# A change to a kernel

A Trainium2 kernel in raw Bass. Each change is traced through the code before it is run; then its result is given, and at the end why.

## The inputs

From the reference program:

~~~python
D_MODEL = 1024
BATCH = 1
SEQ = 2048
DEPTH = 1
MEM_LEN = 256
GLA_HEADS = 4
GLA_DK = D_MODEL // 16
GLA_DV = D_MODEL // 8
GLA_KW = GLA_HEADS * GLA_DK
GLA_WIDTH = GLA_HEADS * GLA_DV
GLA_GATE_RANK = 16
GLA_TAU = 16.0
GLA_CHUNK = 64
CONV_CH = D_MODEL // 4
CONV_WIDTH = 3
XA_HEADS = 4
XA_DH = D_MODEL // 16
XA_WIDTH = XA_HEADS * XA_DH
MIX_WIDTH = GLA_WIDTH + CONV_CH + XA_WIDTH
IN_SIZES = (GLA_KW, GLA_KW, GLA_WIDTH, GLA_WIDTH, GLA_GATE_RANK,
            CONV_CH, CONV_CH, CONV_CH, XA_WIDTH)
IN_COLS = sum(IN_SIZES)
D_FF = 4 * D_MODEL
LN_EPS = 1e-5
RMS_EPS = 1e-6
kernel_name = "hybrid_gla_shortconv_memxattn_deepnorm"
_drawn_inputs = setup_inputs
def setup_inputs(seed: int = 0) -> dict:
    key = jax.random.key(seed)
    ks = jax.random.split(key, 20)
    f32 = jnp.float32
    beta = (8.0 * DEPTH) ** -0.25
    def nrm(k, shape, scale):
        return jax.random.normal(k, shape, f32) * scale
    L = DEPTH
    return {
        "x": jax.random.normal(ks[0], (BATCH, SEQ, D_MODEL), f32),
        "mem": jax.random.normal(ks[1], (BATCH, MEM_LEN, D_MODEL), f32),
        "w_in": nrm(ks[2], (L, D_MODEL, IN_COLS), D_MODEL ** -0.5),
        "w_gate_up": nrm(ks[3], (L, GLA_GATE_RANK, GLA_KW), GLA_GATE_RANK ** -0.5),
        "b_gate": nrm(ks[4], (L, GLA_KW), 0.1),
        "conv_w": nrm(ks[5], (L, CONV_WIDTH, CONV_CH), CONV_WIDTH ** -0.5),
        "gla_norm_g": 1.0 + nrm(ks[6], (L, GLA_DV), 0.02),
        "w_mem_kv": nrm(ks[7], (L, D_MODEL, 2 * XA_WIDTH), D_MODEL ** -0.5),
        "w_out": nrm(ks[8], (L, MIX_WIDTH, D_MODEL), beta * MIX_WIDTH ** -0.5),
        "ln1_g": 1.0 + nrm(ks[9], (L, D_MODEL), 0.02),
        "ln1_b": nrm(ks[10], (L, D_MODEL), 0.02),
        "w_ff1": nrm(ks[11], (L, D_MODEL, D_FF), D_MODEL ** -0.5),
        "w_ff2": nrm(ks[12], (L, D_FF, D_MODEL), beta * D_FF ** -0.5),
        "ln2_g": 1.0 + nrm(ks[13], (L, D_MODEL), 0.02),
        "ln2_b": nrm(ks[14], (L, D_MODEL), 0.02),
    }
def setup_inputs(seed=0):
    import zlib
    import numpy as np
    out = dict(_drawn_inputs(seed))
    spreads = {}
    factors = {'b_gate': 6.1,
     'gla_norm_g': 22.899,
     'ln1_g': 2.734,
     'ln1_b': 2.766,
     'ln2_g': 7.522,
     'ln2_b': 7.883,
     'mem': 3.957,
     'w_mem_kv': 3.886}
    for name, (base, spread) in spreads.items():
        noise = np.random.default_rng([zlib.crc32(name.encode()), seed]).standard_normal(out[name].shape)
        drawn = base * np.exp(spread * noise) if base else spread * noise
        out[name] = __import__('jax').numpy.asarray(drawn.astype(out[name].dtype))
    for name, factor in factors.items():
        out[name] = (out[name] * factor).astype(out[name].dtype)
    return out
~~~

## The kernel

This version passes the check below. Parts that the changes do not touch are left out, as marked.

~~~python
from contextlib import ExitStack
import concourse.bass as bass
from concourse import mybir
F32 = mybir.dt.float32
F32R = mybir.dt.float32r
U8 = mybir.dt.uint8
ALU = mybir.AluOpType
ACT = mybir.ActivationFunctionType
AX_X = mybir.AxisListType.X
P = 128
BLK = 512
CH = 128
NCH = BLK // CH
LEVELS = [1, 2, 4, 8, 16, 32, 64]
DK, DV, HEADS = 64, 128, 4
RANK = 16
LN_EPS, RMS_EPS = 1e-5, 1e-6
ALPHA = 2.0 ** 0.25
TAU = 16.0
RAW = 2
RING = 4
J_OUT_A, J_XQ, J_Q, J_OUT_B, J_K, J_C0, J_H0, J_V = 0, 4, 6, 8, 12, 14, 15, 16
J_B0, J_G0, J_G1, J_C1, J_H1, J_B1, J_G2, J_G3 = range(20, 28)
GATE_TILE = [J_G0, J_G1, J_G2, J_G3]
SC_XT, SC_XA, SC_GLA, SC_USES = 0, 4, 12, 20
OB_XA, OB_GLA, OB_USES = 0, 4, 12
AUX_LOW, AUX_GATE, AUX_GLA, AUX_PAIR, AUX_USES = 0, 1, 3, 7, 17
ACT_STEPS_FIRST, ACT_STEPS = 12, 24
DVE_STEPS_FIRST, DVE_STEPS = 88, 100
K_ORDER = [3, 0, 2, 1]
K_READY = [2, 5, 6, 8]
ROWS_USED_B = 34
Y_TILE = [6, 7, 4, 0, 1, 5, 2, 3]
class Shared:
    pass
def three_products(pe):
    def three(dst, a_hi, a_lo, b_hi, b_lo, first, last, onto=False):
        pe.matmul(dst, a_hi, b_lo, start=first, stop=False, skip_group_check=onto)
        pe.matmul(dst, a_lo, b_hi, start=False, stop=False, skip_group_check=onto)
        return pe.matmul(dst, a_hi, b_hi, start=False, stop=last, skip_group_check=onto)
    return three
def hybrid_layer(nc, x, mem, w_in, w_gate_up, b_gate, conv_w, gla_norm_g, w_mem_kv, w_out,
                 ln1_g, ln1_b, w_ff1, w_ff2, ln2_g, ln2_b, normed, out):
    S, D = x.shape[1], x.shape[2]
    KT = D // P
    NBLK = S // BLK
# ... lines 47 to 61 left out
    SLOT_COL = {J_Q: 0, J_Q + 1: 128, J_K: 256, J_K + 1: 384, J_XQ: COL_XQ, J_XQ + 1: COL_XQ + 128,
# ... lines 63 to 72 left out
    with ExitStack() as ctx:
        def sb(name, shape, dt=F32):
            return ctx.enter_context(nc.sbuf_tensor(name, shape, dt))
        def sem(name):
            return ctx.enter_context(nc.semaphore(name))
# ... lines 78 to 80 left out
        ident = sb("ident", [P, P])
# ... lines 82 to 93 left out
        with ExitStack() as expand:
            def expand_sb(name, shape, dt=F32):
                return expand.enter_context(nc.sbuf_tensor(name, shape, dt))
# ... lines 97 to 109 left out
            with ExitStack() as early:
                early.enter_context(nc.sbuf_tensor("x_lo_first", [P, 3, 7, 512], F32R))
# ... lines 112 to 116 left out
        with ExitStack() as contract:
            def contract_sb(name, shape, dt=F32):
                return contract.enter_context(nc.sbuf_tensor(name, shape, dt))
# ... lines 120 to 126 left out
        y_hi = sb("y_hi", [P, KT, BLK], F32R)
        y_lo = sb("y_lo", [P, KT, BLK], F32R)
        xT_hi = sb("xT_hi", [P, KT, BLK], F32R)
        xT_lo = sb("xT_lo", [P, KT, BLK], F32R)
        qT = sb("qT", [P, 2, BLK])
        kT = sb("kT", [P, 2, BLK])
        v_rows = sb("v_rows", [P, NCH, HEADS * DV])
        xqT = sb("xqT", [P, 2, BLK])
        u = sb("u", [P, 2, BLK + 2])
        gate = sb("gate", [P, 2, BLK])
        k_dec = sb("k_dec", [P, BLK])
        b_last = sb("b_last", [P, 2, NCH])
# ... lines 139 to 145 stand in the diff
        rr = sb("rr", [P, 2, BLK])
        gin = sb("gin", [P, 2, BLK])
        y_raw = sb("y_raw", [P, 2, BLK])
        xy_raw = sb("xy_raw", [P, 2, BLK])
        xp = sb("xp", [P, 4, M])
        xpT = sb("xpT", [P, 2, 4 * P])
        k_dec_rows = xp[:, 0:2, :].rearrange("p a (b n) -> p (a b) n", n=P)
        probs = xpT[:, 0, 0:2 * CH]
        mkT = sb("mkT", [P, 2, M])
        mv = sb("mv", [P, 2, 256])
        masks = sb("masks", [P, 6, 2 * 64], U8)
# ... lines 157 to 163 left out
        head_sum = few[:, 24:26]
# ... lines 165 to 171 left out
        sc_banks = ctx.enter_context(nc.psum_tensor("sc", [P, 2, 512], F32))
        sc = [sc_banks[:, i, :] for i in range(2)]
        ob = ctx.enter_context(nc.psum_tensor("ob", [P, 512], F32))
# ... lines 175 to 178 left out
        main_free = [sem(f"main_free{i}") for i in range(RING)]
        sc_done = [sem(f"sc_done{i}") for i in range(2)]
        sc_free = [sem(f"sc_free{i}") for i in range(2)]
        ob_done, ob_free = sem("ob_done"), sem("ob_free")
        aux_done, aux_free = sem("aux_done"), sem("aux_free")
        x_landed = [sem(f"x_landed{i}") for i in range(4)]
        res_landed = [sem(f"res_landed{i}") for i in range(4)]
        stored = [sem(f"stored{i}") for i in range(4)]
        mem_landed = [sem(f"mem_landed{i}") for i in range(2)]
        small_landed, const_done, const_step = sem("small_landed"), sem("const_done"), sem("const_step")
        xt_hi_done = sem("xt_hi_done")
        low_hi_done, low_split = sem("low_hi_done"), sem("low_split")
# ... lines 191 to 197 stand in the diff
        act_step, dve_step, xy_copied = sem("act_step"), sem("dve_step"), sem("xy_copied")
        ff.banks, ff.main_banks, ff.sc_banks = [sc[0], sc[1], ob, aux], main_banks, sc_banks
        ff.main, ff.xg_banks = main, [[sc[0], sc[1]], [ob, aux]]
        ff.col_landed = sem("col_landed")
        ff.x_piece_landed = [sem(f"x_piece_landed{i}") for i in range(2)]
        ff.xg_done, ff.x_evac, ff.x_sum = sem("xg_done"), sem("x_evac"), sem("x_sum")
        ff.x_hi_done, ff.x_lo_done = sem("x_hi_done"), sem("x_lo_done")
        ff.w1_landed = [sem(f"w1_landed{i}") for i in range(4)]
        ff.w_sum, ff.slot_used = sem("w_sum"), sem("slot_used")
        ff.sem, ff.raw, ff.w_hi, ff.w_lo, ff.ident, ff.eps_ln = sem, raw, w_hi, w_lo, ident, eps_ln
        ff.hi_done, ff.lo_done, ff.row_used = hi_done, lo_done, row_used
        ff.main_free, ff.main_done, ff.stored = main_free, main_done, stored
        ff.first_slot = 28 * NBLK + 4
        ff.h_dram = nc.dram_tensor("h_dram", (2, 7, 16, P, 512), F32, kind="Internal").ap()
        ff.t_dram = nc.dram_tensor("t_dram", (4, 16, P, 512), F32, kind="Internal").ap()
        ff.xop_dram = nc.dram_tensor("xop_dram", (P, 4, 7, 512), F32, kind="Internal").ap()
        block = ctx.enter_context(nc.Block())
        def mixer_blocks_over(eng):
            eng.wait_ge(lo_done, 28 * NBLK)
            eng.wait_ge(yhi_ready, 8 * NBLK)
            eng.wait_ge(y_ready, 8 * NBLK)
            eng.wait_ge(main_done, 28 * NBLK - 4)
            eng.wait_ge(aux_done, AUX_USES * NBLK)
        def slot_n(t, j):
            if isinstance(t, int) and t == 0 and j < 8:
                return j
            return 28 * t - 4 + j
        def turn(t, j):
            if isinstance(t, int) and t == 0 and j < 8:
                return j // 4
            return 7 * t - 1 + j // 4
        def raw_turn(t, j):
            if isinstance(t, int) and t == 0 and j < 8:
# ... lines 231 to 236 left out
        def level_view(tile, s):
            return tile.rearrange("p (n w) -> p n w", w=2 * s)
        class Steps:
            def __init__(self, eng, semaphore, base):
                self.eng, self.semaphore, self.base, self.count = eng, semaphore, base, 0
            def mark(self, ins):
                ins.then_inc(self.semaphore, 1)
                self.count += 1
            def settle(self):
                self.eng.wait_ge(self.semaphore, self.base + self.count)
        @block.sync
        def _(sp):
            def load(t, j, source):
# ... lines 250 to 252 left out
                dst = raw[:, j % RAW, :].rearrange("p (k n) -> p k n", k=shape[1])
                sp.dma_start(dst, source).then_inc(raw_landed[j % RAW], 16)
            for i in range(4):
                src = wkv_v[:, :, P * i:P * i + P] if i < 2 else wkv_v[:, 4 * (i - 2):4 * (i - 2) + 4, 256:512]
# ... lines 257 to 276 left out
        def _(pool):
            pool.memset(ident[:, :], 0.0).then_inc(const_step, 1)
            pool.dma_start(rows[:, 2, :], mem[0, 0:P, :]).then_inc(mem_landed[0], 16)
            pool.wait_ge(const_step, 1)
            pool.affine_select(out=ident[:, :], in_=ident[:, :], compare_op=ALU.not_equal, fill=1.0, base=0,
                               pattern=[[-1, P]], channel_multiplier=1).then_inc(const_done, 1)
# ... lines 283 to 287 left out
            pool.memset(eps_ln[:, :], LN_EPS).then_inc(const_done, 1)
            for dst, src in ((low_raw, win_v[:, :, COL_LOW:COL_LOW + RANK]),
# ... lines 290 to 293 left out
                with nc.allow_non_contiguous_dma(reason="a few short rows, once"):
                    pool.dma_start(dst, src).then_inc(small_landed, 16)
# ... lines 296 to 299 left out
            for dst, src in ((ff.g1_col, ln1_g), (ff.b1_col, ln1_b)):
                with nc.allow_non_contiguous_dma(reason="one value a partition, once"):
                    pool.dma_start(dst[:, :], src[0].rearrange("(k p) -> p k", p=P)).then_inc(ff.col_landed, 16)
            pool.memset(mask_f, 1.0).then_inc(const_step, 1)
            for m in range(2):
                pool.wait_ge(sc_done[0], m + 1)
                pool.wait_ge(sc_done[1], m + 1)
                pool.dma_start(rows[:, 2 + m, :], x_rows[P * (2 + m):P * (3 + m), :]).then_inc(x_landed[2 + m], 16)
            pool.wait_ge(const_step, 2)
            for l, s in enumerate(LEVELS[:6]):
# ... lines 310 to 313 left out
            for l, s in enumerate(LEVELS[:6]):
# ... lines 315 to 318 left out
            pool.tensor_copy(masks[:, :, 0:64], mask_f)
            pool.tensor_copy(masks[:, :, 64:128], mask_f).then_inc(const_done, 1)
            def load_rows(t, j, landed):
                pool.nop(nofuse=True)
                pool.dma_start(rows[:, j, :], x_rows[bass.ds(BLK * t + P * j, P), :]).then_inc(landed[j], 16)
            def transposed(t, j):
                pool.wait_ge(sc_done[0], SC_USES * t + 2 + SC_XT + j + 1)
                pool.wait_ge(sc_done[1], SC_USES * t + 2 + SC_XT + j + 1)
            def store_normed(t, j):
# ... lines 328 to 350 stand in the diff
                pool.nop(nofuse=True)
                pool.tensor_tensor(y_lo[:, Y_TILE[i], :], src, y_hi[:, Y_TILE[i], :].bitcast(F32), ALU.subtract
                                   ).then_inc(y_ready, 1)
# ... lines 354 to 370 stand in the diff
                    store_normed(t, j)
# ... lines 372 to 378 stand in the diff
                mixer_block(t, t + 1, x_landed)
            mixer_block(NBLK - 1, NBLK - 1, res_landed)
            mixer_blocks_over(pool)
            for j in range(4):
                pool.wait_ge(stored[j], 32)
            for q in range(8):
                if q >= 2:
# ... lines 386 to 392 left out
        def _(pe):
            three = three_products(pe)
            def transposes(u_sc, j):
                for b in range(2):
                    pe.wait_ge(sc_free[b], u_sc)
                    for k in range(4):
                        src = rows[:, j, P * (4 * b + k):P * (4 * b + k) + P]
                        ins = pe.transpose(sc[b][:, P * k:P * k + P], src, ident[:, :])
                    ins.then_inc(sc_done[b], 1)
            def column_quarter(t, j, q):
                if q == 0:
                    pe.wait_ge(lo_done, slot_n(t, j) + 1)
                    pe.wait_ge(main_free[j % 4], turn(t, j))
# ... lines 406 to 415 left out
            def row_piece(t, j0, i, c, a_hi, a_lo, kt0):
# ... lines 417 to 419 left out
                if i == 0:
                    pe.wait_ge(main_free[c], turn(t, j0))
                hi = w_hi[:, j % RING, :].rearrange("p (k n) -> p k n", k=2)
                lo = w_lo[:, j % RING, :].rearrange("p (k n) -> p k n", k=2)
                tok = slice(P * c, P * c + P)
                for k in range(2):
                    ins = three(main[c][:, :], a_hi[:, kt0 + k, tok], a_lo[:, kt0 + k, tok], hi[:, k, :],
# ... lines 427 to 429 left out
                elif c == 3:
                    ins.then_inc(row_used, 1)
            def output_piece(t, j0, i, c):
                if j0 == J_OUT_A and c == 0:
                    pe.wait_ge(y_ready, 8 * (t - 1) + K_READY[i])
                row_piece(t, j0, i, c, y_hi, y_lo, 2 * K_ORDER[i])
            def aux_turn(t, use):
                pe.wait_ge(aux_free, AUX_USES * t + use)
            def transpose_k(t, hp):
                pe.wait_ge(prep_ready, 2 * t + hp + 1)
                aux_turn(t, AUX_GLA + AUX_PAIR * hp)
                for c in range(NCH):
                    ins = pe.transpose(aux[:, P * c:P * c + P], k_dec[:, CH * c:CH * c + CH], ident[:, :])
                ins.then_inc(aux_done, 1)
            def score(t, hp, c):
# ... lines 445 to 451 stand in the diff
                    if l == 0:
                        k_side = kT[:, hp, tok]
                    elif l < 6:
                        k_side = k_lev[:, l - 1, tok]
# ... lines 456 to 463 stand in the diff
                          ).then_inc(sc_done[1], 1)
            def attend(t, hp, c):
                tok = slice(CH * c, CH * c + CH)
                for e in range(2):
                    pe.wait_ge(sc_free[e], SC_USES * t + 2 + SC_GLA + 4 * hp + c + 1)
                pe.wait_ge(ob_free, OB_USES * t + OB_GLA + 4 * hp + c)
                aux_turn(t, AUX_GLA + AUX_PAIR * hp + 1 + c)
                if hp == 0:
                    pe.wait_ge(main_free[c], turn(t, J_V) + 1)
                for e in range(2):
                    vh = v_rows[:, c, DV * (2 * hp + e):DV * (2 * hp + e) + DV]
                    pe.matmul(ob[:, DV * e:DV * e + CH], vh, probs[:, CH * e:CH * e + CH], start=True, stop=False)
                    ins = pe.matmul(ob[:, DV * e:DV * e + CH], state[:, hp, e, :], q_dec[:, tok],
                                    start=False, stop=True)
                ins.then_inc(ob_done, 1)
                ins = pe.matmul(aux[:, 0:2 * DV], k_dec_rows[:, c, :], v_rows[:, c, 2 * DV * hp:2 * DV * hp + 2 * DV],
                                start=True, stop=True)
                ins.then_inc(aux_done, 1)
            def mean_square(t, hp, e):
                aux_turn(t, AUX_GLA + AUX_PAIR * hp + 5 + e)
                pe.wait_ge(sq_ready, 4 * t + 2 * hp + e + 1)
                pe.matmul(aux[:, :], ones[:, :], rr[:, e, :], start=True, stop=True).then_inc(aux_done, 1)
            def xattn_score(t, j):
                if j == 0:
                    for i in range(2):
                        pe.wait_ge(main_free[i], turn(t, J_XQ) + 1)
                for e in range(2):
                    pe.wait_ge(sc_free[e], SC_USES * t + 2 + SC_XA + 2 * j)
                    for i in range(2):
                        ins = pe.matmul(sc[e][:, M * i:M * i + M], xqT[64 * e:64 * e + 64, i, P * j:P * j + P],
                                        mkT[64 * e:64 * e + 64, i, :], start=True, stop=True)
                    ins.then_inc(sc_done[e], 1)
            def xattn_transpose(t, j):
                pe.wait_ge(xp_ready, 4 * t + j + 1)
                for m in range(2):
                    pe.wait_ge(sc_free[m], SC_USES * t + 2 + SC_XA + 2 * j + 1)
                    for h in range(4):
                        ins = pe.transpose(sc[m][:, P * h:P * h + P], xp[:, h, P * m:P * m + P], ident[:, :])
                    ins.then_inc(sc_done[m], 1)
            def xattn_attend(t, j):
                pe.wait_ge(sc_free[0], SC_USES * t + 2 + SC_XA + 2 * j + 2)
                pe.wait_ge(sc_free[1], SC_USES * t + 2 + SC_XA + 2 * j + 2)
                pe.wait_ge(ob_free, OB_USES * t + OB_XA + j)
                for i in range(2):
                    for m in range(2):
                        ins = pe.matmul(ob[:, 2 * P * i:2 * P * i + 2 * P], mv[:, m, P * i:P * i + P],
                                        xpT[:, m, 2 * P * i:2 * P * i + 2 * P], start=(m == 0), stop=(m == 1))
                ins.then_inc(ob_done, 1)
            def mixer_block(t, with_out):
                def x_transposes(j):
                    pe.wait_ge(x_landed[j], 16 * (t + 1))
                    transposes(SC_USES * t + 2 + SC_XT + j, j)
# ... lines 516 to 520 left out
                pe.wait_ge(sc_free[0], SC_USES * t + 2 + 4)
                pe.wait_ge(sc_free[1], SC_USES * t + 2 + 4)
# ... lines 523 to 587 left out
            pe.wait_ge(const_done, 1)
# ... lines 589 to 591 left out
            pe.wait_ge(sc_free[0], 2)
            pe.wait_ge(sc_free[1], 2)
# ... lines 594 to 600 left out
            for i in range(2):
                pe.wait_ge(lo_done, 3 + i)
                for m in range(2):
                    for k in range(4):
                        tok = slice(P * m, P * m + P)
# ... lines 606 to 610 left out
            pe.wait_ge(const_done, 2)
# ... lines 612 to 615 left out
            pe.wait_ge(sc_free[0], SC_USES * NBLK + 2)
            pe.wait_ge(sc_free[1], SC_USES * NBLK + 2)
            pe.wait_ge(ob_free, OB_USES * NBLK)
            pe.wait_ge(aux_free, AUX_USES * NBLK)
            for piece in range(32):
                half, i, c = piece // 16, piece // 4 % 4, piece % 4
                if half == 0 and c == 0:
                    pe.wait_ge(y_ready, 8 * (NBLK - 1) + K_READY[i])
# ... lines 624 to 642 left out
        def _(act):
# ... lines 644 to 651 left out
            def xT_part(n, uses, b, j):
                act.wait_ge(sc_done[b], uses + 1)
                act.activation(xT_hi[:, 4 * b:4 * b + 4, P * j:P * j + P],
                               sc[b][:, :].rearrange("p (k n) -> p k n", k=4), ACT.Copy).then_inc(xt_hi_done, 1)
            def gate_in(t, i):
                if i < 2 and isinstance(t, int) and t == 0:
                    act.wait_ge(const_done, 3)
                    return
                if i in (2, 5):
                    j = J_H0 if i == 2 else J_H1
                    act.wait_ge(main_free[j % 4], turn(t, j) + 1)
                else:
                    act.wait_ge(yraw_ready, 6 * t + {0: -1, 1: 0, 3: 2, 4: 3}[i])
            def y_part(t, i):
                if i < 2:
                    if not (isinstance(t, int) and t == 0):
                        tile_done(t, J_OUT_B + 3)
                    src = xy_raw[:, i, :]
                    act.wait_ge(xy_copied, 4 * t + 4)
                    act.wait_ge(ob_free, OB_USES * t + OB_XA + 4)
                else:
                    act.wait_ge(yraw_ready, 6 * t + i - 2 + 1)
                    src = y_raw[:, i % 2, :]
                act.activation(y_hi[:, Y_TILE[i], :], src, ACT.Copy).then_inc(yhi_ready, 1)
            def gate_copy(t, h, steps):
                act.wait_ge(aux_done, AUX_USES * t + AUX_GATE + h + 1)
                act.activation(gate[:, h, :], aux[:, :], ACT.Identity, bias=gate_bias[:, h:h + 1]
                               ).then_inc(aux_free, 1)
                act.wait_ge(aux_free, AUX_USES * t + AUX_GATE + h + 1)
                act.wait_ge(on_ready, 4 * t)
                steps.mark(act.activation(rr[:, h, :], gate[:, h, :], ACT.Abs))
                steps.settle()
                steps.mark(act.activation(rr[:, h, :], rr[:, h, :], ACT.Exp, scale=-1.0))
                steps.settle()
# ... lines 686 to 692 stand in the diff
                    act.activation(view, view, ACT.Exp, scale=1.0 / TAU)
                act.activation(k_top[:, :, :], k_top[:, :, :], ACT.Exp, scale=1.0 / TAU)
                act.activation(k_dec[:, :], k_dec[:, :], ACT.Exp, scale=1.0 / TAU)
                if hp == 1:
                    act.wait_ge(ob_done, OB_USES * t + OB_GLA + 4)
                act.activation(q_dec[:, :], gate[:, hp, :], ACT.Exp, scale=1.0 / TAU)
                act.activation(decay_last[:, :], b_last[:, hp, :], ACT.Exp, scale=1.0 / TAU).then_inc(exp_ready, 1)
            def copy_k_dec(t, hp):
# ... lines 701 to 703 left out
            def copy_o(t, hp, c):
# ... lines 705 to 707 left out
                act.activation(oT[:, :, CH * c:CH * c + CH], ob[:, 0:2 * CH].rearrange("p (e n) -> p e n", e=2),
# ... lines 709 to 714 left out
            def inverse_rms(t, hp, e):
                use = AUX_USES * t + AUX_GLA + AUX_PAIR * hp + 5 + e
                act.wait_ge(aux_done, use + 1)
                act.activation(rr[:, e, :], aux[:, :], ACT.Ln, scale=1.0 / DV, bias=eps_rms[:, :]).then_inc(aux_free, 1)
                act.wait_ge(aux_free, use + 1)
                act.activation(rr[:, e, :], rr[:, e, :], ACT.Exp, scale=-0.5).then_inc(rms_ready, 1)
            def sigmoid(t, g, steps):
                tile_done(t, GATE_TILE[g])
                use = (1, 2, 4, 5)[g]
                gate_in(t, use)
                buf = gin[:, use % 2, :]
                steps.mark(act.activation(buf, main[GATE_TILE[g] % 4][:, :], ACT.Exp, scale=-1.0))
                steps.settle()
                steps.mark(act.activation(buf, buf, ACT.Ln, bias=ones[:, 0:1]))
                steps.settle()
                act.activation(buf, buf, ACT.Exp, scale=-1.0).then_inc(gin_ready, 1)
            def conv_c(t, ch):
# ... lines 732 to 734 left out
                act.activation(gin[:, ch, :], main[j % 4][:, :], ACT.Copy).then_inc(main_free[j % 4], 1)
            def copy_tile(t, j, dst, scale=1.0):
                tile_done(t, j)
                act.activation(dst, main[j % 4][:, :], ACT.Copy, scale=scale).then_inc(main_free[j % 4], 1)
# ... lines 739 to 748 left out
            def mixer_block(t, with_out, steps):
# ... lines 750 to 759 left out
                act.wait_ge(y_ready, 8 * t)
# ... lines 761 to 767 left out
                for j in range(4):
                    act.wait_ge(xmax_ready, 4 * t + j + 1)
                    for e in range(2):
                        act.wait_ge(sc_done[e], SC_USES * t + 2 + SC_XA + 2 * j + 1)
# ... lines 772 to 775 left out
                        ins.then_inc(sc_free[e], 1)
                    act.wait_ge(sc_done[0], SC_USES * t + 2 + SC_XA + 2 * j + 2)
                    act.activation(xpT[:, 0, :], sc[0][:, :], ACT.Copy).then_inc(sc_free[0], 1)
# ... lines 779 to 789 left out
                    for e in range(2):
                        r = slice(64 * e, 64 * e + 64)
                        src = ob[r, :].rearrange("p (i e n) -> p i e n", i=2, e=2)[:, :, e, :]
# ... lines 793 to 863 left out
            for i in range(4):
                act.wait_ge(main_done, i + 1)
                if i < 2:
                    act.activation(mkT[:, i, :], main[i][:, 0:M], ACT.Copy).then_inc(main_free[i], 1)
                    split(0, 4 + i)
                else:
                    act.activation(mv[:, i - 2, :], main[i][:, 0:256], ACT.Copy).then_inc(main_free[i], 1)
            act.wait_ge(const_done, 2)
# ... lines 872 to 907 left out
        def _(dve):
# ... lines 909 to 916 left out
            def xT_part(n, b, j):
                dve.wait_ge(xt_hi_done, n + 1)
                dst = (slice(None), slice(4 * b, 4 * b + 4), slice(P * j, P * j + P))
                dve.tensor_tensor(xT_lo[dst], sc[b][:, :].rearrange("p (k n) -> p k n", k=4), xT_hi[dst].bitcast(F32),
                                  ALU.subtract).then_inc(sc_free[b], 1)
            def log_decays(t, hp, steps):
                dve.wait_ge(soft_ready, 2 * t + hp + 1)
                steps.mark(dve.scalar_tensor_tensor(out=gate[:, hp, :], in0=gate[:, hp, :], scalar=0.0,
                                                    in1=rr[:, hp, :], op0=ALU.min, op1=ALU.subtract))
                steps.settle()
                for c in range(NCH):
                    steps.mark(dve.tensor_tensor_scan(gate[:, hp, CH * c:CH * c + CH], ones[:, :],
                                                      gate[:, hp, CH * c:CH * c + CH], 0.0, ALU.mult, ALU.add))
                steps.settle()
                steps.mark(dve.tensor_copy(b_last[:, hp, :], gate[:, hp, CH - 1:BLK:CH]))
                steps.settle()
            def exponents_q(t, hp):
# ... lines 934 to 940 stand in the diff
                s = LEVELS[l]
                return k_top[:, :, :] if l == 6 else level_view(k_lev[:, l - 1, :], s)[:, :, 0:s]
            def exponents_k(t, hp):
                for l in range(1, 7):
                    s = LEVELS[l]
                    b = level_view(gate[:, hp, :], s)
                    ref = b[:, :, s - 1:s].to_broadcast([P, BLK // (2 * s), s])
                    dve.tensor_tensor(k_side(l), ref, b[:, :, 0:s], ALU.subtract)
                dve.tensor_tensor(k_dec[:, :].rearrange("p (c w) -> p c w", w=CH),
                                  b_last[:, hp, :].unsqueeze(2).to_broadcast([P, NCH, CH]),
                                  gate[:, hp, :].rearrange("p (c w) -> p c w", w=CH), ALU.subtract
                                  ).then_inc(expo_ready, 1)
            def decayed(t, hp):
                for j in (J_Q + hp, J_K + hp):
# ... lines 955 to 962 stand in the diff
                    dve.tensor_tensor(k_side(l), k_side(l), level_view(kT[:, hp, :], s)[:, :, 0:s], ALU.mult)
                dve.tensor_tensor(q_dec[:, :], q_dec[:, :], qT[:, hp, :], ALU.mult)
                dve.tensor_tensor(k_dec[:, :], k_dec[:, :], kT[:, hp, :], ALU.mult).then_inc(prep_ready, 1)
            def mask_scores(t, hp, c, steps):
                use = SC_USES * t + 2 + SC_GLA + 4 * hp + c + 1
                if isinstance(t, int) and t == 0 and hp == 0 and c == 0:
                    dve.wait_ge(const_done, 3)
                dve.wait_ge(sc_done[1], use)
                for e in range(2):
                    steps.mark(dve.tensor_scalar(probs[:, CH * e:CH * e + CH], ident[:, :], sc[1][:, 384 + e:385 + e],
                                                 None, ALU.mult))
                steps.settle()
                steps.mark(dve.tensor_copy(level_view(probs[0:64, :], 64)[:, :, 64:128],
                                           sc[1][0:64, 256:384].rearrange("p (e n) -> p e n", e=2)))
                dve.wait_ge(sc_done[0], use)
                for l, s in enumerate(LEVELS[:6]):
                    if l == 4:
                        dve.wait_ge(sc_free[0], use)
                    else:
                        steps.settle()
                    dve.nop(nofuse=True)
                    ins = dve.copy_predicated(level_view(probs, s)[:, :, s:2 * s],
                                              masks[:, l, :].rearrange("p (n w) -> p n w", w=s),
                                              sc[l // 4][:, P * (l % 4):P * (l % 4) + P].rearrange(
                                                  "p (n w) -> p n w", w=s))
                    if l == 3:
                        ins.then_inc(sc_free[0], 1)
                    elif l == 5:
                        ins.then_inc(sc_free[1], 1)
                    else:
                        steps.mark(ins)
            def update_state(t, hp, c):
                dve.wait_ge(aux_done, AUX_USES * t + AUX_GLA + AUX_PAIR * hp + 1 + c + 1)
                for e in range(2):
                    r = slice(64 * e, 64 * e + 64)
                    ins = dve.scalar_tensor_tensor(out=state[r, hp, e, :], in0=state[r, hp, e, :],
                                                   scalar=decay_last[r, c:c + 1], in1=aux[r, DV * e:DV * e + DV],
                                                   op0=ALU.mult, op1=ALU.add)
                ins.then_inc(aux_free, 1)
            def normalise_o(t, hp):
                for e in range(2):
                    dve.wait_ge(rms_ready, 4 * t + 2 * hp + e + 1)
                    dve.scalar_tensor_tensor(out=oT[:, e, :], in0=oT[:, e, :], scalar=rms_g[:, 0:1], in1=rr[:, e, :],
                                             op0=ALU.mult, op1=ALU.mult).then_inc(on_ready, 1)
            def silu(t, g):
                j, use = GATE_TILE[g], (1, 2, 4, 5)[g]
                buf = gin[:, use % 2, :]
                dve.wait_ge(gin_ready, 4 * t + g + 1)
                dve.tensor_tensor(buf, buf, main[j % 4][:, :], ALU.mult).then_inc(main_free[j % 4], 1)
            def y_place(t, i):
                dve.wait_ge(y_ready, 8 * t + max(i - 1, 2))
            def gated(t, g):
                j, use, i = GATE_TILE[g], (1, 2, 4, 5)[g], (3, 4, 6, 7)[g]
                dve.wait_ge(on_ready, 4 * t + g + 1)
                dve.wait_ge(main_free[j % 4], turn(t, j) + 1)
                y_place(t, i)
                dve.tensor_tensor(y_raw[:, i % 2, :], oT[:, g % 2, :], gin[:, use % 2, :], ALU.mult
                                  ).then_inc(yraw_ready, 1)
            def conv_input(t, ch, j, steps):
                steps.mark(dve.tensor_copy(u[:, ch, 0:2], u[:, ch, BLK:BLK + 2]))
                steps.settle()
                tile_done(t, j)
                c_tile = J_C0 if ch == 0 else J_C1
                dve.wait_ge(main_free[c_tile % 4], turn(t, c_tile) + 1)
                dve.tensor_tensor(u[:, ch, 2:BLK + 2], gin[:, ch, :], main[j % 4][:, :], ALU.mult
                                  ).then_inc(main_free[j % 4], 1)
            def conv(t, ch, j, steps):
                acc = y_raw[:, ch, :]
                h_tile = J_H0 if ch == 0 else J_H1
                dve.wait_ge(main_free[h_tile % 4], turn(t, h_tile) + 1)
                y_place(t, 2 + 3 * ch)
                steps.mark(dve.tensor_scalar(acc, u[:, ch, 0:BLK], taps[:, ch, 0:1], None, ALU.mult))
                for w in (1, 2):
                    steps.settle()
                    steps.mark(dve.scalar_tensor_tensor(out=acc, in0=u[:, ch, w:w + BLK], scalar=taps[:, ch, w:w + 1],
# ... lines 1038 to 1040 left out
                dve.tensor_tensor(acc, acc, main[j % 4][:, :], ALU.mult).then_inc(yraw_ready, 1)
                dve.wait_ge(yraw_ready, 6 * t + 3 * ch + 1)
                dve.tensor_copy(xmax[:, 0:1], main[j % 4][:, 0:1]).then_inc(main_free[j % 4], 1)
            def output_tile(t, j0, half, c):
# ... lines 1045 to 1047 left out
                dst = rows[:, c, 512 * half:512 * half + 512]
                dve.scalar_tensor_tensor(out=dst, in0=dst, scalar=ALPHA, in1=main[c][:, :],
                                         op0=ALU.mult, op1=ALU.add).then_inc(main_free[c], 1)
            def statistics(t, j0, c, steps):
                dve.wait_ge(main_free[c], turn(t, j0) + 1)
# ... lines 1053 to 1058 left out
                dve.tensor_scalar(nmean[:, c:c + 1], mvar[:, c, 0:1], -1.0, None, ALU.mult).then_inc(ln_stats, 1)
            def softmax_max(t, j, steps):
                for e in range(2):
                    dve.wait_ge(sc_done[e], SC_USES * t + 2 + SC_XA + 2 * j + 1)
# ... lines 1063 to 1065 left out
                dve.tensor_scalar(xnmax[:, :], xmax[:, :], -1.0, None, ALU.mult).then_inc(xmax_ready, 1)
            def softmax_norm(t, j, steps):
                for e in range(2):
                    dve.wait_ge(sc_free[e], SC_USES * t + 2 + SC_XA + 2 * j + 1)
# ... lines 1070 to 1074 left out
            def mixer_block(t, with_out, steps):
# ... lines 1076 to 1089 left out
                for j in range(4):
# ... lines 1091 to 1102 left out
                    dve.wait_ge(sc_done[1], SC_USES * t + 2 + SC_XA + 2 * j + 2)
                    dve.tensor_copy(xpT[:, 1, :], sc[1][:, :]).then_inc(sc_free[1], 1)
# ... lines 1105 to 1157 left out
                mask_scores(t, 1, 3, steps)
                conv(t, 1, J_B1, steps)
                update_state(t, 1, 3)
                next_split(t, J_B1)
                silu(t, 2)
                next_split(t, J_G2)
                normalise_o(t, 1)
                gated(t, 2)
# ... lines 1166 to 1172 stand in the diff
            for e in range(2):
                for h in range(2):
                    dve.memset(head_sum[64 * e:64 * e + 64, h:h + 1], float(e == h))
            split(0, 0)
            split(0, 1)
            for m in range(2):
                for b in range(2):
                    xT_part(2 * m + b, b, m)
            split(0, 2)
            split(0, 3)
# ... lines 1183 to 1187 left out
            dve.wait_ge(const_done, 2)
            steps = Steps(dve, dve_step, 0)
            mixer_block(0, False, steps)
            assert steps.count == DVE_STEPS_FIRST, steps.count
            for t in range(1, NBLK):
                steps = Steps(dve, dve_step, DVE_STEPS_FIRST + DVE_STEPS * (t - 1))
                mixer_block(t, True, steps)
                assert steps.count == DVE_STEPS, steps.count
            steps = Steps(dve, dve_step, DVE_STEPS_FIRST + DVE_STEPS * (NBLK - 1))
# ... lines 1197 to 1230 left out
HALF_CHUNKS, CHUNKS, PRODUCTS = 8, 16, 7
EXPAND_SLOTS = PRODUCTS * CHUNKS
X_OF = (0, 4, 5, 3, 1, 2, 6)
X_STEPS = 8
PIECE_USE = (0, 0, 1, 1, 2, 2, 3, 4)
# ... lines 1236 to 1246 left out
def load_x_piece(eng, ff, normed, q, half, at):
    dst = ff.x_piece_of[at][:, :].rearrange("p (k a j n) -> p k a j n", k=2, a=2, j=2)
    quarter, kt = q % 2, q // 2 % 4
    for k in range(2):
        t0 = 1024 * half + 512 * k + 256 * quarter
        for j in range(2):
            src = normed[t0:t0 + 256, 512 * j + P * kt:512 * j + P * kt + P].rearrange("(a p) n -> p a n", p=P)
            eng.dma_start(dst[:, k, :, j, :], src).then_inc(ff.x_piece_landed[at], 16)
def x_transposes(pe, ff, q):
    at = piece_set(q)
    banks = ff.xg_banks[q % 2] if q < X_STEPS else ff.xg_banks[1]
    use = PIECE_USE[q] if q < X_STEPS else q - 3
    src = ff.x_piece_of[at][:, :].rearrange("p (t j n) -> p t j n", t=4, j=2)
    pe.wait_ge(ff.x_piece_landed[at], 64 * (use + 1))
# ... lines 1261 to 1268 left out
def x_evacuate(act, ff, q):
    at, kt = piece_set(q), q // 2 % 4
# ... lines 1271 to 1276 left out
    for j in range(2):
        act.wait_ge(ff.xg_done, 2 * q + j + 1)
        act.activation(ops[:, 512 * j:512 * j + 512], banks[j][:, :], ACT.Identity,
                       scale=ff.g1_col[:, 4 * j + kt:4 * j + kt + 1], bias=ff.b1_col[:, 4 * j + kt:4 * j + kt + 1]
# ... lines 1281 to 1291 left out
def x_parts(ff, q):
    kt, tok = q // 2, slice(256 * (q % 2), 256 * (q % 2) + 256)
# ... lines 1294 to 1314 left out
    elif o in (0, 5, 6):
# ... lines 1316 to 1351 left out
def feed_forward(nc, block, ff, w1_v, w2_rows, normed, out_rows, ln1_g, ln1_b, ln2_g, ln2_b, HALF, NT):
    sem, acc = ff.sem, ff.acc
# ... lines 1354 to 1384 left out
        at, o = (slice(2 * (r % 2), 2 * (r % 2) + 2), X_OF[r // 2])
# ... lines 1386 to 1394 left out
    def _(sp):
        def store(chunk, p):
            dst = ff.h_dram[chunk // HALF_CHUNKS, p, 2 * (chunk % HALF_CHUNKS):2 * (chunk % HALF_CHUNKS) + 2, :, :]
            sp.dma_start(dst.rearrange("f p n -> p f n"), h_tile[p][:, :, :]).then_inc(h_stored[p], 16)
        def load(hf, p, k):
# ... lines 1400 to 1404 left out
            dst, landed = ff.w_raw[s % 4], ff.fb_landed[s % 4]
            sp.dma_start(dst[:, 0:512], ff.h_dram[hf, p, k, :, :]).then_inc(landed, 16)
            row = 512 * (k // 2) + P * (k % 2)
            if p in (1, 2, 4, 6):
# ... lines 1409 to 1411 left out
                src = ff.t_dram[t, k, :, :]
            else:
                j, d = {0: (0, 0), 3: (1, 1), 5: (1, 0)}[p]
                src = w2_rows[row + 256 * j:row + 256 * j + P, 512 * d:512 * d + 512]
            sp.dma_start(dst[:, 512:1024], src).then_inc(landed, 16)
# ... lines 1417 to 1462 left out
    def _(pool):
        for chunk in range(HALF_CHUNKS):
# ... lines 1465 to 1468 left out
            kt, tok = chunk // 2, slice(256 * (chunk % 2), 256 * (chunk % 2) + 256)
# ... lines 1470 to 1502 left out
        for dst, src in ((g1_row, ln1_g), (b1_row, ln1_b), (g2_row, ln2_g), (b2_row, ln2_b)):
            pool.dma_start(dst[:, :], src.to_broadcast([P, dst.shape[1]])).then_inc(row_landed, 16)
# ... lines 1505 to 1509 left out
        for row in (g1_row, b1_row):
            pool.tensor_scalar(row[:, :], row[:, :], ALPHA, None, ALU.mult).then_inc(row_scaled, 1)
        pool.wait_ge(row_scaled, 2)
        def init(hf):
            for i, (c, d) in enumerate(INIT_ORDER):
                cols = slice(512 * d, 512 * d + 512)
# ... lines 1516 to 1521 left out
        def finish(hf, c):
            n = NT * hf + c + 1
            pool.wait_ge(ln_out, n)
            pool.tensor_tensor(acc[hf][:, c, :], acc[hf][:, c, :], g2_row[:, :], ALU.mult).then_inc(scale_step, 1)
# ... lines 1526 to 1539 left out
    def _(pe):
        three = three_products(pe)
        def expand(chunk):
            a, b = pairs[chunk % 2], pairs[1 - chunk % 2]
            for o in range(PRODUCTS):
# ... lines 1545 to 1554 left out
                elif o == 1 and chunk == 0:
                    pe.wait_ge(ff.main_free[0], FIRST // 4)
                    pe.wait_ge(ff.main_free[1], FIRST // 4)
# ... lines 1558 to 1565 left out
                for f in range(2):
                    cols = slice(P * f, P * f + P)
# ... lines 1568 to 1576 left out
        def piece(hf, p, k, t):
            n = FIRST + EXPAND_SLOTS + CONTRACT_SLOTS * hf + KF * p + k
            bank = groups[(hf + p) % 2 if p < 6 else hf][t]
            tok = slice(P * t, P * t + P)
# ... lines 1581 to 1583 left out
        def contract(hf, p):
            if hf == 0 and p == 0:
                pe.wait_ge(z_done, 3 * CHUNKS)
            elif hf == 0 and p == 1:
                pe.wait_ge(z21_read, CHUNKS)
                pe.wait_ge(ff.main_free[2], FIRST // 4)
                pe.wait_ge(ff.main_free[3], FIRST // 4)
# ... lines 1591 to 1610 left out
    def _(act):
        def snapshot(chunk, i, src):
# ... lines 1613 to 1619 left out
            act.activation(tile[:, :, :], src[:, :, :], ACT.Copy).then_inc(snap_done, 1)
# ... lines 1621 to 1630 left out
        def normalise(hf, c):
# ... lines 1632 to 1634 left out
            act.activation(rstd[:, c:c + 1], rstd[:, c:c + 1], ACT.Exp, scale=-0.5).then_inc(ln_step, 1)
# ... lines 1636 to 1695 left out
    def _(dve):
        def statistics(hf, c, n):
# ... lines 1698 to 1703 left out
            dve.tensor_scalar(nmean[:, c:c + 1], mvar[:, c, 0:1], -1.0, None, ALU.mult).then_inc(ln_stats, 1)
        def completed(chunk, i, src, tile):
            dve.wait_ge(slot_used, PRODUCTS * chunk + 4 + i)
            dve.wait_ge(snap_done, 3 * chunk + 3)
            dve.tensor_tensor(tile[:, :, :], src[:, :, :], tile[:, :, :], ALU.add).then_inc(z_done, 1)
# ... lines 1709 to 1720 left out
        def add(hf, p, t):
            c, d, dst = acc_tile(hf, p, t)
# ... lines 1723 to 1726 left out
            dve.tensor_tensor(dst, dst, bank[:, :], ALU.add).then_inc(fo_free, 1)
# ... lines 1728 to 1788 left out
        for i, c in enumerate(range(TAIL, NT)):
            dve.wait_ge(ln_out, NT + c + 1)
            dve.tensor_tensor(acc[1][:, c, :], acc[1][:, c, :], g2_row[:, :], ALU.mult).then_inc(tail_step, 1)
# ... lines 1792 to 1807 left out
    B, S, D = inputs["x"].shape
# ... lines 1809 to 1813 left out
~~~

## The check

Each version is built for the chip and then run in the instruction-level simulator with its race detector on. The run must end, and the outputs must be finite and agree with the reference within bounds. A version can fail by a data race, a semaphore race, a deadlock, NaN or inf, wrong values, a read of memory that it has not written, or a refusal by the build. The simulator fills memory that was never written with NaN and refuses most reads of bytes that still belong to an earlier tile. The race detector takes semaphore waits and drains, with what follows from them, as order. Queue order serves between TensorE's matmuls and transposes, except in the row-tile case below; on another engine it does not order a compute instruction's write after an earlier compute instruction's read, whatever the distance. It also counts as data races, when nothing orders them, two engines on one PSUM bank and 32-partition quadrant, reads included; two matmuls from different row tiles of one tiling mode into one bank and quadrant; and two Pool instructions in which different Q7 cores both read or both write the same 16 partitions, the cores being counted from each operand's start partition. A wait on an engine's compute instruction covers its earlier compute instructions. Most reads of SBUF or PSUM bytes last written under another tensor's name are refused, padding included.

## Change 1, to the kernel above

~~~diff
--- before.py
+++ after.py
@@ -139,9 +139,9 @@
         decay_last = sb("decay_last", [P, NCH])
         k_lev = sb("k_lev", [P, 5, BLK])
         k_top = sb("k_top", [P, NCH, 64])
-        q_lev = sb("q_lev", [P, 7, 2, BLK // 2])
+        q_lev = sb("q_lev", [P, 7, BLK // 2])
         q_dec = sb("q_dec", [P, BLK])
-        state = sb("state", [P, 2, 2, DV])
+        state = sb("state", [P, 2, DV])
         oT = sb("oT", [P, 2, BLK])
         rr = sb("rr", [P, 2, BLK])
         gin = sb("gin", [P, 2, BLK])
@@ -191,7 +191,6 @@
         ln_stats, ln_rstd, ln_out = sem("ln_stats"), sem("ln_rstd"), sem("ln_out")
         soft_ready = sem("soft_ready")
         expo_ready, exp_ready, prep_ready = sem("expo_ready"), sem("exp_ready"), sem("prep_ready")
-        high_step, high_ready = sem("high_step"), sem("high_ready")
         sq_ready, rms_ready, on_ready = sem("sq_ready"), sem("rms_ready"), sem("on_ready")
         gin_ready, yraw_ready, yhi_ready, y_ready = sem("gin_ready"), sem("yraw_ready"), sem("yhi_ready"), sem("y_ready")
         xmax_ready, xp_ready = sem("xmax_ready"), sem("xp_ready")
@@ -328,23 +327,6 @@
                 pool.wait_ge(ln_out, 4 * (t - 1) + j + 1)
                 pool.nop(nofuse=True)
                 pool.dma_start(normed[bass.ds(BLK * (t - 1) + P * j, P), :], rows[:, j, :]).then_inc(stored[j], 16)
-            def decayed_high(t, hp):
-                if isinstance(t, int) and t == 0 and hp == 0:
-                    pool.wait_ge(const_done, 3)
-                else:
-                    pool.wait_ge(y_ready, 8 * t + 2 * hp)
-                pool.wait_ge(main_free[(J_Q + hp) % 4], turn(t, J_Q + hp) + 1)
-                pool.wait_ge(exp_ready, 4 * t + 2 * hp + 1)
-                pool.nop(nofuse=True)
-                r = slice(64, P)
-                for l, s in enumerate(LEVELS):
-                    pool.tensor_tensor(q_lev[r, l, 1, :].rearrange("p (n w) -> p n w", w=s),
-                                       q_lev[r, l, 0, :].rearrange("p (n w) -> p n w", w=s),
-                                       level_view(qT[r, hp, :], s)[:, :, s:2 * s], ALU.mult).then_inc(high_step, 1)
-                pool.wait_ge(high_step, 14 * t + 7 * hp + 7)
-                pool.nop(nofuse=True)
-                pool.memset(q_lev[r, :, 0, :], 0.0).then_inc(high_ready, 1)
-                pool.wait_ge(high_ready, 2 * t + hp + 1)
             def y_low(t, i):
                 src = xy_raw[:, i, :] if i < 2 else y_raw[:, i % 2, :]
                 pool.wait_ge(yhi_ready, 8 * t + i + 1)
@@ -354,17 +336,15 @@
             for j in range(4):
                 transposed(0, j)
                 load_rows(1, j, x_landed)
-            decayed_high(0, 0)
+            pool.wait_ge(const_done, 3)
             y_low(0, 0)
             y_low(0, 1)
-            decayed_high(0, 1)
             for i in range(2, 8):
                 y_low(0, i)
             def mixer_block(t, next_t, landed):
                 for j in range(4):
                     transposed(t, j)
                     load_rows(t - 1, j, res_landed)
-                decayed_high(t, 0)
                 y_low(t, 0)
                 y_low(t, 1)
                 for j in range(4):
@@ -372,7 +352,6 @@
                 for j in range(4):
                     pool.wait_ge(stored[j], 16 * t)
                     load_rows(next_t, j, landed)
-                decayed_high(t, 1)
                 for i in range(2, 8):
                     y_low(t, i)
             for t in range(1, NBLK - 1):
@@ -445,7 +424,6 @@
                 tok = slice(CH * c, CH * c + CH)
                 if c == 0:
                     pe.wait_ge(prep_ready, 2 * t + hp + 1)
-                    pe.wait_ge(high_ready, 2 * t + hp + 1)
                 for l in range(7):
                     if l % 4 == 0:
                         pe.wait_ge(sc_free[l // 4], SC_USES * t + 2 + SC_GLA + 4 * hp + c)
@@ -456,8 +434,10 @@
                     else:
                         k_side = k_top[:, c, :]
                     rows_out = P if l < 6 else 64
-                    ins = pe.matmul(sc[l // 4][0:rows_out, P * (l % 4):P * (l % 4) + P], k_side,
-                                    q_lev[:, l, :, 64 * c:64 * c + 64], start=True, stop=True)
+                    for e in range(2):
+                        head, cols = slice(64 * e, 64 * e + 64), P * (l % 4) + 64 * e
+                        ins = pe.matmul(sc[l // 4][0:rows_out, cols:cols + 64], k_side[head, :],
+                                        q_lev[head, l, 64 * c:64 * c + 64], start=True, stop=True)
                     if l == 3:
                         ins.then_inc(sc_done[0], 1)
                 pe.matmul(sc[1][:, 384:386], gate[:, hp, tok], head_sum[:, :], start=True, stop=True
@@ -473,7 +453,8 @@
                 for e in range(2):
                     vh = v_rows[:, c, DV * (2 * hp + e):DV * (2 * hp + e) + DV]
                     pe.matmul(ob[:, DV * e:DV * e + CH], vh, probs[:, CH * e:CH * e + CH], start=True, stop=False)
-                    ins = pe.matmul(ob[:, DV * e:DV * e + CH], state[:, hp, e, :], q_dec[:, tok],
+                    head = slice(64 * e, 64 * e + 64)
+                    ins = pe.matmul(ob[:, DV * e:DV * e + CH], state[head, hp, :], q_dec[head, tok],
                                     start=False, stop=True)
                 ins.then_inc(ob_done, 1)
                 ins = pe.matmul(aux[:, 0:2 * DV], k_dec_rows[:, c, :], v_rows[:, c, 2 * DV * hp:2 * DV * hp + 2 * DV],
@@ -686,7 +667,7 @@
                 act.activation(rr[:, h, :], rr[:, h, :], ACT.Ln, bias=ones[:, 0:1]).then_inc(soft_ready, 1)
             def exponentials(t, hp):
                 act.wait_ge(expo_ready, 4 * t + 2 * hp + 1)
-                act.activation(q_lev[:, :, 0, :], q_lev[:, :, 0, :], ACT.Exp, scale=1.0 / TAU).then_inc(exp_ready, 1)
+                act.activation(q_lev[:, :, :], q_lev[:, :, :], ACT.Exp, scale=1.0 / TAU).then_inc(exp_ready, 1)
                 act.wait_ge(expo_ready, 4 * t + 2 * hp + 2)
                 for l in range(1, 6):
                     view = level_view(k_lev[:, l - 1, :], LEVELS[l])[:, :, 0:LEVELS[l]]
@@ -934,7 +915,7 @@
                 for l, s in enumerate(LEVELS):
                     b = level_view(gate[:, hp, :], s)
                     ref = b[:, :, s - 1:s].to_broadcast([P, BLK // (2 * s), s])
-                    ins = dve.tensor_tensor(q_lev[:, l, 0, :].rearrange("p (n w) -> p n w", w=s), b[:, :, s:2 * s], ref,
+                    ins = dve.tensor_tensor(q_lev[:, l, :].rearrange("p (n w) -> p n w", w=s), b[:, :, s:2 * s], ref,
                                             ALU.subtract)
                 ins.then_inc(expo_ready, 1)
             def k_side(l):
@@ -955,8 +936,8 @@
                     dve.wait_ge(main_free[j % 4], turn(t, j) + 1)
                 dve.wait_ge(exp_ready, 4 * t + 2 * hp + 1)
                 for l, s in enumerate(LEVELS):
-                    dst = q_lev[0:64, l, 0, :].rearrange("p (n w) -> p n w", w=s)
-                    dve.tensor_tensor(dst, dst, level_view(qT[0:64, hp, :], s)[:, :, s:2 * s], ALU.mult)
+                    dst = q_lev[:, l, :].rearrange("p (n w) -> p n w", w=s)
+                    dve.tensor_tensor(dst, dst, level_view(qT[:, hp, :], s)[:, :, s:2 * s], ALU.mult)
                 dve.wait_ge(exp_ready, 4 * t + 2 * hp + 2)
                 dve.tensor_tensor(gate[:, hp, :], qT[:, hp, :], kT[:, hp, :], ALU.mult)
                 for l, s in enumerate(LEVELS[1:], 1):
@@ -995,7 +976,7 @@
                 dve.wait_ge(aux_done, AUX_USES * t + AUX_GLA + AUX_PAIR * hp + 1 + c + 1)
                 for e in range(2):
                     r = slice(64 * e, 64 * e + 64)
-                    ins = dve.scalar_tensor_tensor(out=state[r, hp, e, :], in0=state[r, hp, e, :],
+                    ins = dve.scalar_tensor_tensor(out=state[r, hp, :], in0=state[r, hp, :],
                                                    scalar=decay_last[r, c:c + 1], in1=aux[r, DV * e:DV * e + DV],
                                                    op0=ALU.mult, op1=ALU.add)
                 ins.then_inc(aux_free, 1)
@@ -1166,9 +1147,8 @@
                 silu(t, 3)
                 gated(t, 3)
                 next_split(t, J_G3)
-            dve.memset(q_lev[:, :, 1, :], 0.0)
             dve.memset(k_lev[:, :, :], 0.0)
-            dve.memset(state[:, :, :, :], 0.0)
+            dve.memset(state[:, :, :], 0.0)
             dve.memset(u[:, :, :], 0.0)
             for e in range(2):
                 for h in range(2):
~~~

### Trace

1. The hunks in order.
- Allocation: `q_lev` goes from [P, 7, 2, 256] to [P, 7, 256] and `state` from [P, 2, 2, 128] to [P, 2, 128].
- Semaphores: `high_step` and `high_ready` go.
- Pool: `decayed_high` and its four calls go, and a `const_done` wait of 3 stands before `y_low(0, 0)`.
- PE `score`: the `high_ready` wait goes. One 128-row matmul per level becomes two matmuls over partitions 0-63 and 64-127, both into bank `sc[l // 4]`.
- PE `attend`: the state matmul contracts 64 rows per head into `ob`.
- ACT: the first exponential covers the whole new `q_lev`.
- DVE: `exponents_q`, `decayed` and `update_state` take the new shapes, `decayed` now covering 128 partitions. The memset of the zero half goes and the `state` memset is reshaped.

2. Space and names. `q_lev` falls from 14336 to 7168 bytes a partition, and `state` from 2048 to 1024. The total shrinks. `high_ready` was incremented by the removed memset and waited on in the removed helper and the removed PE line; `high_step` was used only in the helper. No printed line still names either one.

3. Who writes `q_lev` before PE reads it? `exponents_q` writes all seven levels on 128 partitions and increments `expo_ready`. ACT waits for `4 * t + 2 * hp + 1`, exponentiates and increments `exp_ready`. DVE waits for `exp_ready`, multiplies by `qT[:, hp, :]` on all partitions, and ends `decayed` with `.then_inc(prep_ready, 1)`. PE waits for `2 * t + hp + 1`: 1 at t=0 hp=0, 2 at t=0 hp=1, and 5 at t=2 hp=0. That wait also covers the earlier DVE multiplies. The writes are complete and ordered without Pool.

4. Do the Pool waits that disappear leave a later Pool access bare? `decayed_high` waited for `const_done` or `y_ready`, for `main_free`, for `exp_ready`, and for its own two semaphores. The new `pool.wait_ge(const_done, 3)` keeps the first. The surviving `y_low` begins with `pool.wait_ge(yhi_ready, 8 * t + i + 1)`, whose increment follows the ACT copy reading the same source. The row loads and normed stores carry their own waits. Part of `y_low` is left out, but the data it reads did not come from `decayed_high`.

5. Is the head arithmetic right? Formerly `q_lev[:, l, 0, :]` was zero on partitions 64-127 and `[:, l, 1, :]` zero on 0-63, so a 128-row contraction gave the two heads separately. Now head e contracts partitions 64e to 64e+63 of both operands. Its 64 output columns are `P * (l % 4) + 64 * e`. For l=0 they are 0-63 and 64-127; for l=3, 384-447 and 448-511; for l=5 in `sc[1]`, 128-191 and 192-255. For l=6 they are 256-319 and 320-383, then columns 384-385 hold the head sums. The layout matches what `mask_scores` reads. Values are the same on paper.

6. `state`: `update_state` writes `state[r, hp, :]` for rows 0-63 at e=0 and rows 64-127 at e=1, each from its own column range of `aux`. `attend` reads `state[head, hp, :]` with `q_dec[head, tok]`. The old tensor's cross-head half stayed zero from the memset, so dropping it changes no value. `dve.memset(state[:, :, :], 0.0)` still gives the first read defined bytes.

7. Operand legality of the new matmuls. The stationary side is `k_side[head, :]`, 64 partitions by 128 columns (64 at l=6); the moving side is 64 partitions by 64 columns. Both start at the same partition, 0 or 64, and the output starts at PSUM partition 0. `xattn_score` already contracts partitions `64 * e:64 * e + 64`. The Trainium skill's TensorE page takes the row tile from where the operands start in SBUF, and 0 and 64 are allowed starts. Nothing here points to a refusal.

8. Which row tiles meet in one bank? Run `score(0, 0, 0)`. At l=0, `sc_free[0]` is waited on once, before the e loop. The e=0 matmul uses array rows 0-63 and writes `sc[0]` partitions 0-127, columns 0-63. The e=1 matmul uses rows 64-127 and writes `sc[0]` partitions 0-127, columns 64-127. Both have K=64 and M=128, so they are of one tiling mode. Both touch all four quadrants of the same 2 KiB bank; disjoint columns do not separate them. The only `then_inc` on these matmuls comes after the e loop at l=3, and no wait stands between e=0 and e=1.

9. Could TensorE queue order close this? The Trainium skill's PSUM page says that two TensorE writes from different row tiles of one mode into one bank and quadrant raise a collision. It gives error 1004 at four or more fp32 columns; these have 64. The check likewise gives queue order between TensorE instructions except across row tiles. Matmuls in distinct row groups run concurrently in the array, so in-order completion is no exclusion. The suspicion holds.

10. Is it a rare path? At l=1, 2 and 3 the same pair repeats in `sc[0]`. At l=4 and 5 it is in `sc[1]`. At l=6, K=M=64 and the pair meets in `sc[1]` on quadrants 0 and 1. The end of one level and the start of the next are also row tile 64 followed by row tile 0. This repeats for every c in 0 to 3, both hp and every block, so the first score call already has it. By contrast `xattn_score` sends e=0 to `sc[0]` and e=1 to `sc[1]`, so its two row tiles do not share a bank.

11. `attend` as well: the e=0 state matmul uses rows 0-63 into `ob`, then a full 128-row `vh` matmul follows into the same bank, then the e=1 state matmul uses rows 64-127. A full-array matmul stands between the two tiled ones, so this case is less direct. Accumulation flags are sound: the e=0 group is finished before the e=1 `start=True` clears the bits of the bank. The finding does not need this place.

12. Weighing. No wait is left that depends on a missing increment, the shapes agree, memory shrinks, and the arithmetic is equivalent, so a deadlock, unwritten reads and algebraic errors are not expected. The certain fault is the adjacent e=0 and e=1 matmuls in `score`. They lie in different row tiles, in one bank and the same quadrants, with nothing ordering them, on every schedule. The forecast is a data race reported as a PSUM conflict between TensorE instructions, first met in the first score of block 0.

Verdict before the run: it fails with a data race (chance of passing: 4 in 100).

### Result

The version failed with a data race.

~~~text
PsumBankConflict: PSUM bank conflict (core 0): PE WRITE(sc) and the earlier PE WRITE(sc) both use PSUM bank 4, partitions 0-31, and nothing orders them: the earlier instruction is PE instruction #495 and engine PE is only synchronized with PE instructions through #418. PSUM collision: two Tensor Engine matmuls from different row tiles (stationary operands at SBUF partitions 0 and 64, tiling mode 64x128) write the same PSUM bank quadrant (partitions 0-127 and 0-127) without ordering. The PE array runs different row tiles of one tiling mode concurrently; on trn2 this is NRT error 1004 (PSUM_COLLISION) at 4 or more fp32 columns per matmul and silently wrong sums at 1-2 columns.
Prior Instruction I-1222 :  PE Matmult wait:S[sc_free0]>=14 out=[dt.float32@sc_set:[[1024, 128], [1, 64]]] in=[dt.float32@q_lev_set:[[1792, 64], [1, 64]], dt.float32@kT_set:[[1024, 64], [1, 128]]] start_tensor_calc=True stop_tensor_calc=True tile_size=(64, 128) tile_position=(0, 0) 
Current Instruction I-1223 :  PE Matmult out=[dt.float32@sc_set+64:[[1024, 128], [1, 64]]] in=[dt.float32@q_lev_set+114688:[[1792, 64], [1, 64]], dt.float32@kT_set+65536:[[1024, 64], [1, 128]]] start_tensor_calc=True stop_tensor_calc=True tile_size=(64, 128) tile_position=(64, 0) 
~~~

## Trying a fix

Step 8 found it: instructions I-1222 and I-1223 are its l=0 pair, positions (0, 0) and (64, 0), in PSUM bank 4, with PE synchronized only through #418. Step 11's state pair in `ob` is alike. Each head change needs a completion wait.

~~~diff
--- before.py
+++ after.py
@@ -191,4 +191,5 @@
         ln_stats, ln_rstd, ln_out = sem("ln_stats"), sem("ln_rstd"), sem("ln_out")
         soft_ready = sem("soft_ready")
+        score_half, attend_half = sem("score_half"), sem("attend_half")
         expo_ready, exp_ready, prep_ready = sem("expo_ready"), sem("exp_ready"), sem("prep_ready")
         sq_ready, rms_ready, on_ready = sem("sq_ready"), sem("rms_ready"), sem("on_ready")
@@ -425,6 +426,8 @@
                 if c == 0:
                     pe.wait_ge(prep_ready, 2 * t + hp + 1)
-                for l in range(7):
-                    if l % 4 == 0:
+                for e, l in [(e, l) for e in range(2) for l in range(7)]:
+                    if e == 1 and l == 0:
+                        pe.wait_ge(score_half, 8 * t + 4 * hp + c + 1)
+                    if e == 0 and l % 4 == 0:
                         pe.wait_ge(sc_free[l // 4], SC_USES * t + 2 + SC_GLA + 4 * hp + c)
                     if l == 0:
@@ -435,9 +438,10 @@
                         k_side = k_top[:, c, :]
                     rows_out = P if l < 6 else 64
-                    for e in range(2):
-                        head, cols = slice(64 * e, 64 * e + 64), P * (l % 4) + 64 * e
-                        ins = pe.matmul(sc[l // 4][0:rows_out, cols:cols + 64], k_side[head, :],
-                                        q_lev[head, l, 64 * c:64 * c + 64], start=True, stop=True)
-                    if l == 3:
+                    head, cols = slice(64 * e, 64 * e + 64), P * (l % 4) + 64 * e
+                    ins = pe.matmul(sc[l // 4][0:rows_out, cols:cols + 64], k_side[head, :],
+                                    q_lev[head, l, 64 * c:64 * c + 64], start=True, stop=True)
+                    if e == 0 and l == 6:
+                        ins.then_inc(score_half, 1)
+                    elif e == 1 and l == 3:
                         ins.then_inc(sc_done[0], 1)
                 pe.matmul(sc[1][:, 384:386], gate[:, hp, tok], head_sum[:, :], start=True, stop=True
@@ -452,4 +456,6 @@
                     pe.wait_ge(main_free[c], turn(t, J_V) + 1)
                 for e in range(2):
+                    if e == 1:
+                        pe.wait_ge(attend_half, 8 * t + 4 * hp + c + 1)
                     vh = v_rows[:, c, DV * (2 * hp + e):DV * (2 * hp + e) + DV]
                     pe.matmul(ob[:, DV * e:DV * e + CH], vh, probs[:, CH * e:CH * e + CH], start=True, stop=False)
@@ -457,4 +463,6 @@
                     ins = pe.matmul(ob[:, DV * e:DV * e + CH], state[head, hp, :], q_dec[head, tok],
                                     start=False, stop=True)
+                    if e == 0:
+                        ins.then_inc(attend_half, 1)
                 ins.then_inc(ob_done, 1)
                 ins = pe.matmul(aux[:, 0:2 * DV], k_dec_rows[:, c, :], v_rows[:, c, 2 * DV * hp:2 * DV * hp + 2 * DV],
~~~

All levels of head 0 finish before head 1 starts, and `attend` waits likewise. `sc_free` and `ob_free` order the next call. Both new counts end at `8 * t + 4 * hp + c + 1`, assuming the left-out calls keep `hp` and `c` order, as the bank counts imply. `sc_done[0]` now follows head 1's l=3; `mask_scores` already waits for both banks, so no cycle arises. The remaining risks are mixed tiling modes in one bank and a hidden fault from the removed Pool waits. Chance of passing: 85 in 100.

The patched version passed the check.

The run passes: a completion wait between heads in `score` cures the fault, keeping the change. It also orders head 0's matmuls in `sc[1]` before head 1's in `sc[0]`, which share no bank. The pair in `attend` is not wholly alike, since the full-height `vh` matmul stands between its two matmuls. No run had the wait in `score` without the one in `attend`, which also holds back the head-1 `vh` matmul. "Each head change needs a completion wait" is too wide: `xattn_score` uses separate banks. The calls stand in left-out lines, and their order was inferred from the bank counts, as the forecast says. The patched version was not run on a chip.

## Why change 1 failed

The deciding rule stands in the message, the check's text and the Trainium skill's PSUM page: different row tiles of one tiling mode run concurrently, and TensorE queue order does not keep them apart in one bank and quadrant.

Before the change, each level was one 128-partition matmul whose zero halves kept the heads apart, so `score` used no second row tile.

A chip would meet the fault too: the message gives error 1004 at 4 or more fp32 columns, and these matmuls have 64. The failing kernel itself was not run on one.

The trace in hindsight. The forecast was right, and for the real cause; steps 8 and 9 decided it.

Step 4 is false in "Part of `y_low` is left out": the diff and the three lines that follow its place in the listing print the whole helper, namely the source, the `yhi_ready` wait, the nop and the subtraction. Nothing rested on this.

Step 11 left the state matmuls in `attend` open, and no result settles whether they need more order. The patched version keeps them, with a wait between the heads.

It also keeps the Pool removal, the 64-partition score operands, the column layout and the smaller `state`. Its pass supports steps 3 to 7, apart from the false remark in step 4.

To carry over. When a matmul is split over row tiles, such as partitions 0-63 and 64-127, check the bank and quadrants of every pair from different row tiles that no wait orders, adjacent or not. Different row tiles of one mode need separate banks or quadrants, or a completion wait or an explicit drain between them, even where the columns are disjoint.
